# A change to a kernel

A Trainium2 kernel in Tile. Each change is traced through the code before it is run; then its result is given, and at the end why.

## The inputs

From the reference program:

~~~python
D_MODEL = 1024
BATCH = 1
SEQ = 256
DEPTH = 2
D_MLSTM = D_MODEL
N_MLSTM_HEADS = 4
MLSTM_HEAD_DIM = D_MLSTM // N_MLSTM_HEADS
D_CONV = D_MODEL
N_CONV_GROUPS = 8
D_MIX = D_MLSTM + D_CONV
D_IN_PROJ = 2 * D_MLSTM + 2 * D_CONV
MLSTM_CONV_K = 4
CONFORMER_CONV_K = 31
CHUNK = 128
D_FF = 4 * D_MODEL
N_ADA = 6
EPS = 1e-6
DEPTH_2 = 1
MEM_LEN = 256
RMS_EPS = 1e-6
NEG_INF = -1e30
FORCE = 1e6
POOL_WINDOWS = (2, 4, 8, 16)
POOL_GROUPS = len(POOL_WINDOWS)
POOL_GROUP_DIM = D_MODEL // 8
POOL_WIDTH = POOL_GROUPS * POOL_GROUP_DIM
NSA_HEADS = 16
NSA_KV_HEADS = 4
NSA_GROUP = NSA_HEADS // NSA_KV_HEADS
HEAD_DIM = 64
NSA_WIDTH = NSA_HEADS * HEAD_DIM
KV_WIDTH = NSA_KV_HEADS * HEAD_DIM
CMP_LEN = 32
CMP_STRIDE = 16
SEL_BLOCK = 64
N_SELECT = 16
WINDOW = 512
NSA_Q_BLOCK = 64
X_HEADS = 4
X_HEAD_DIM = 128
X_WIDTH = X_HEADS * X_HEAD_DIM
N_BUCKETS = 32
MAX_DISTANCE = 128
PEER_HEADS = 8
N_KEYS = 128
N_EXPERTS = N_KEYS * N_KEYS
PEER_QDIM = 256
PEER_HALF = PEER_QDIM // 2
def setup_inputs(seed=0):
    out = dict(first_inputs(seed))
    for name, value in second_inputs(seed + 1).items():
        if name != "x":
            out[name + "_2"] = value
    return out
def setup_inputs(seed=0):
    import zlib
    import numpy as np
    out = dict(_drawn_inputs(seed))
    spreads = {}
    factors = {'b_conv_m': 5.224,
     'g_mh': 3.716,
     'b_dw': 3.966,
     'g_cn': 2.967,
     'b_cn': 8.0,
     'pe_k_2': 64.0,
     'g_mem_2': 8.0,
     'g_ffn_2': 5.874,
     'rel_bias_2': 3.061,
     'pool_scale_2': 3.895}
    for name, (base, spread) in spreads.items():
        noise = np.random.default_rng([zlib.crc32(name.encode()), seed]).standard_normal(out[name].shape)
        drawn = base * np.exp(spread * noise) if base else spread * noise
        out[name] = __import__('jax').numpy.asarray(drawn.astype(out[name].dtype))
    for name, factor in factors.items():
        out[name] = (out[name] * factor).astype(out[name].dtype)
    return out
~~~

## The kernel

This version passes the check below. Parts that the changes do not touch are left out, as marked.

~~~python
import math
from contextlib import ExitStack
import concourse.bass as bass
import concourse.tile as tile
from concourse import mybir
from concourse._compat import with_exitstack
F32 = mybir.dt.float32
F32R = mybir.dt.float32r
U32 = mybir.dt.uint32
AF = mybir.ActivationFunctionType
OP = mybir.AluOpType
PSUM = bass.MemoryType.PSUM
P = 128
T = 256
D = 1024
KC = 8
L1 = 2
N_B = 101
STORE = 72
EPS = 1e-6
DV = 2
COLS = {}
NCOL = 0
def _cols(*entries):
    global NCOL
    for n, w in entries:
        COLS[n] = (NCOL, w)
        NCOL += w
_cols(("c", 8))
for _l in range(L1):
# ... lines 31 to 35 left out
    if _l == 0:
        EARLY = NCOL
_cols((("w_conv_m", 1), 32), (("w_dv", 1), 31 * DV), (("w_dw", 1), 32 * (8 - DV)), ("g_mix_2", 8),
      ("pool_scale_2", 4), ("g_mem_2", 8), ("g_ffn_2", 8), ("g_final_2", 8))
CONST = {}
NCONST = 0
# ... lines 42 to 44 left out
class Stream:
    RAW, HI, LO = 4, 4, 3
    def __init__(self, nc, pool):
        self.nc, self.pool = nc, pool
        self.units = []
        self.n_dma = self.n_hi = self.n_lo = self.n_use = 0
        self.raw, self.hi, self.lo = {}, {}, {}
        self.sub = nc.vector
    def add(self, ap):
        self.units.append(ap)
    def load(self):
        t = self.pool.tile([P, KC, P], F32, name="wraw", tag="wraw", bufs=self.RAW)
        self.nc.sync.dma_start(t, self.units[self.n_dma])
        self.raw[self.n_dma] = t
        self.n_dma += 1
    def pump(self, ahead=None):
        nc, n = self.nc, len(self.units)
        a_hi, a_lo = (self.HI, self.LO) if ahead is None else (ahead, ahead)
        while True:
            moved = False
            while self.n_dma < n and self.n_dma < self.n_lo + self.RAW:
                self.load()
                moved = True
            i = self.n_hi
            if i < self.n_dma and i < self.n_use + a_hi:
                self.hi[i] = self.pool.tile([P, KC, P], F32R, name="whi", tag="whi", bufs=self.HI)
                nc.scalar.copy(self.hi[i], self.raw[i])
                self.n_hi += 1
                moved = True
            i = self.n_lo
            if i < self.n_hi and i < self.n_use + a_lo:
                self.lo[i] = self.pool.tile([P, KC, P], F32R, name="wlo", tag="wlo", bufs=self.LO)
                self.sub.tensor_tensor(out=self.lo[i], in0=self.raw.pop(i), in1=self.hi[i].bitcast(F32),
                                       op=OP.subtract)
                self.n_lo += 1
                moved = True
            if not moved:
                break
    def next(self):
        self.pump()
        i = self.n_use
        assert i < self.n_lo
        self.n_use += 1
        return self.hi.pop(i), self.lo.pop(i)
@with_exitstack
def build(ctx: ExitStack, tc: tile.TileContext, A, out, stop=None):
    nc = tc.nc
    ctx.enter_context(tc.manual_schedule())
    ADA = 2.8
    ADV = 2.0
    VA = False
    VB = False
    VQ = 0
    BM = 1
    F = (4, 1, 4)
    B = (2, 5, 4, 3, 5, 1)
    V = (4, 1, 3, 4)
    PK = (0,)
    ORD = (1, 0, 2, 3)
    const = ctx.enter_context(tc.tile_pool(name="const", bufs=1))
    wp = ctx.enter_context(tc.tile_pool(name="wp", bufs=1))
    act = ctx.enter_context(tc.tile_pool(name="act", bufs=11))
    sm = ctx.enter_context(tc.tile_pool(name="sm", bufs=2))
    ps = ctx.enter_context(tc.tile_pool(name="ps", bufs=1, space=PSUM))
    dram = ctx.enter_context(tc.tile_pool(name="dram", bufs=1, space=bass.MemoryType.DRAM))
    b1_stack = ExitStack()
    b1 = b1_stack.enter_context(tc.tile_pool(name="b1", bufs=1))
    def big(name, shape=(P, KC, T), dt=F32):
        return act.tile(list(shape), dt, name=name, tag="act")
    def small(name, n=T, bufs=2):
        return sm.tile([P, n], F32, name=name, tag=name, bufs=bufs)
    def mm_bank():
        return ps.tile([P, 512], F32, name="mm", tag="mm", bufs=2)
    def aux_bank():
        return ps.tile([P, 512], F32, name="aux", tag="aux", bufs=2)
    def acc_bank():
        return ps.tile([P, 512], F32, name="acc", tag="acc", bufs=4)
    mm = nc.tensor.matmul
    sc = nc.scalar
    ve = nc.vector
    cols = [const.tile([P, n], F32, name=f"cols{i}") for i, n in enumerate((EARLY, NCOL - EARLY))]
    nc.sync.dma_start(cols[0], A["cols"][:, 0:EARLY])
    def col(name, l=None, i=0, n=1):
        o, w = COLS[(name, l)] if l is not None else COLS[name]
        t, o = (cols[0], o) if o < EARLY else (cols[1], o - EARLY)
        return t[:, o + i:o + i + n]
    x = const.tile([P, KC, T], F32, name="x")
    cst = const.tile([P, NCONST - P], F32, name="cst")
    ident = const.tile([P, P], F32, name="ident")
    nc.sync.dma_start(ident, A["cst"][:, 0:P])
    def load_x():
        nc.sync.dma_start(x, A["xT"])
    def load_consts():
        nc.sync.dma_start(cst, A["cst"][:, P:])
        nc.sync.dma_start(cols[1], A["cols"][:, EARLY:])
    def cc(name, i=0, n=None):
        o, w = CONST[name]
        return cst[:, o - P + i:o - P + i + (n or w)]
    eps = const.tile([P, 1], F32, name="eps")
    nc.gpsimd.memset(eps, EPS)
    ones = {}
    for d in (1, 128, 256):
        ones[d] = const.tile([P, P], F32, name=f"ones{d}")
        nc.gpsimd.memset(ones[d], 1.0 / d)
    table = [None]
    def tab(name):
        if table[0] != name:
            sc.preload_act_table_set(name)
            table[0] = name
    LNEXP, SILU, EXP = "natural_log_exp_and_others", "silu_and_others", "exp_and_others"
    GELU = "gelu_and_others"
    tables = {AF.Ln: (LNEXP,), AF.Exp: (EXP, LNEXP), AF.Tanh: (SILU, EXP, GELU), AF.Silu: (SILU,), AF.Gelu: (GELU,)}
    def actv(o, i, func, **kw):
        if func in tables and table[0] not in tables[func]:
            tab(tables[func][0])
        sc.activation(o, i, func, **kw)
    pending = []
    def flush():
        while pending:
            pending.pop(0)()
    def split_chunk(src, hi, lo):
        sc.copy(hi, src)
        pending.append(lambda: ve.tensor_tensor(out=lo, in0=src, in1=hi.bitcast(F32), op=OP.subtract))
    later = []
    def run_later():
        while later:
            later.pop(0)()
    bgq, fillq = [], []
    credit = [0.0]
    def bg(budget):
        credit[0] += budget
        while bgq and credit[0] > 0:
            try:
                credit[0] -= next(bgq[0]) or 1.0
            except StopIteration:
                bgq.pop(0)
        if not bgq:
            credit[0] = 0.0
    def fill(n):
        while n > 0 and fillq:
            try:
                next(fillq[0])
                n -= 1
            except StopIteration:
                fillq.pop(0)
    def finish(g):
        for _ in g:
            pass
    ws = Stream(nc, wp)
    def three(o, hi, lo, rhs, start, stop):
        xh, xl = rhs
        mm(o, hi, xh, start=start, stop=False)
        mm(o, hi, xl, start=False, stop=False)
        mm(o, lo, xh, start=False, stop=stop)
    def unit(rhs, o, start, stop):
        flush()
        hi, lo = ws.next()
        for k in range(KC):
            three(o, hi[:, k, :], lo[:, k, :], rhs[k], start and k == 0, stop and k == KC - 1)
            if k == 3:
                run_later()
    def unit_pair(rhs, outs):
        flush()
        w = [ws.next() for _ in outs]
        for k in range(KC):
            for o, (hi, lo) in zip(outs, w):
                three(o, hi[:, k, :], lo[:, k, :], rhs[k], k == 0, k == KC - 1)
            if k == 3:
                run_later()
    def pairs(hi, lo):
        return [(hi[:, k, :], lo[:, k, :]) for k in range(KC)]
    def sum_acc(o, sq, k):
        mm(o[:, :T], ones[1], sq, start=k == 0, stop=k == KC - 1)
    def rstd_of(o):
        r = small("rs_r")
        tab(LNEXP)
        actv(r, o[:, :T], AF.Ln, bias=eps, scale=1.0 / D)
        actv(r, r, AF.Exp, scale=-0.5)
        return r
    def sumsq(src):
        o = aux_bank()
        for k in range(KC):
            q = small("sq", bufs=2)
            actv(q, src[:, k, :], AF.Square)
            sum_acc(o, q, k)
        return o
    def modulated(src, o, scale, shift, pump=False):
        r = rstd_of(o)
        fill(F[2])
        hi, lo = big("h_h", dt=F32R), big("h_l", dt=F32R)
        for k in range(KC):
            t = small("ta", bufs=3)
            ve.scalar_tensor_tensor(out=t, in0=src[:, k, :], scalar=scale[:, k:k + 1], in1=r, op0=OP.mult, op1=OP.mult)
            flush()
            if shift is None:
                split_chunk(t, hi[:, k, :], lo[:, k, :])
            else:
                b = shift[:, k:k + 1]
                actv(hi[:, k, :], t, AF.Identity, bias=b)
                pending.append(lambda k=k, t=t, b=b: ve.scalar_tensor_tensor(
                    out=lo[:, k, :], in0=t, scalar=b, in1=hi[:, k, :].bitcast(F32), op0=OP.add, op1=OP.subtract))
            if pump and k < 2:
                ws.pump(k + 1)
            elif k in PK:
                ws.pump()
        return pairs(hi, lo)
    def premod(l, g, isc):
        s = b1.tile([P, KC], F32, name="premod", tag="premod", bufs=2)
        ve.scalar_tensor_tensor(out=s, in0=mods[l][:, isc * 8:isc * 8 + 8], scalar=1.0, in1=col(g, l, n=8),
                                op0=OP.add, op1=OP.mult)
        return s
    def gated(l, g, igt):
        s = b1.tile([P, KC], F32, name="gated", tag="gated", bufs=2)
        ve.tensor_tensor(out=s, in0=mods[l][:, igt * 8:igt * 8 + 8], in1=col(g, l, n=8), op=OP.mult)
        return s
    def sum_squares(o, so, k, st):
        if k == 0:
            st["acc"] = small("sqa", bufs=1)
            tab(LNEXP)
        q = st["acc"] if k == 0 else small("sq", bufs=2)
        actv(q, o, AF.Square)
        if 0 < k < 6:
            nc.gpsimd.tensor_tensor(out=st["acc"], in0=st["acc"], in1=q, op=OP.add)
        if k == 6:
            later.append(lambda: mm(so[:, :T], ones[1], q, start=True, stop=False))
            later.append(lambda: mm(so[:, :T], ones[1], st["acc"], start=False, stop=False))
        if k == 7:
            later.append(lambda: mm(so[:, :T], ones[1], q, start=False, stop=True))
    def evict_y(os, y, k, gcol, so, st):
        for i, o in enumerate(os):
            sum_squares(o, so, k + i, st)
        for i, o in enumerate(os):
            actv(y[:, k + i, :], o, AF.Identity, scale=gcol[:, k + i:k + i + 1])
    def residual(y, so):
        run_later()
        r = rstd_of(so)
        fill(F[0])
        o = aux_bank()
        for k in range(0, KC, 2):
            ts = [small("ta", bufs=3) for _ in range(2)]
            for i, t in enumerate(ts):
                ve.tensor_tensor(out=t, in0=y[:, k + i, :], in1=r, op=OP.mult)
            for i, t in enumerate(ts):
                ve.tensor_tensor(out=x[:, k + i, :], in0=x[:, k + i, :], in1=t, op=OP.add)
                q = small("sq", bufs=2)
                actv(q, x[:, k + i, :], AF.Square)
                sum_acc(o, q, k + i)
            fill(F[1] if k < 6 else 0)
        return o
    tab(SILU)
    csil = const.tile([P, KC], F32, name="csil")
    actv(csil, col("c", n=8), AF.Silu)
    crep = const.tile([P, KC, 32], F32, name="crep")
    ve.tensor_copy(crep, csil[:, :, None].to_broadcast([P, KC, 32]))
    mods = [const.tile([P, 48], F32, name=f"mod{l}") for l in range(L1)]
    def ada(l, part, bank, ahead, eng, vector=False, first=None):
        wt = {}
        def load(n, eng=eng):
            if n < 4:
                wt[n] = big("wada", (P, 2, D))
                eng.dma_start(wt[n], A["w_ada"][l, 2 * n * P:2 * (n + 1) * P, part * D:(part + 1) * D].rearrange(
                    "(a p) d -> p a d", a=2))
        for n in range(ahead):
            load(n, first or eng)
            if ahead == 4:
                yield
        yield ADA
        if vector:
            acc = big("wacc", (P, 2, D))[:, 0, :]
            for n in range(4):
                w = wt.pop(n)
                for a in range(2):
                    c = csil[:, 2 * n + a:2 * n + a + 1]
                    if n + a == 0:
                        ve.tensor_scalar(acc, w[:, a, :], c, None, op0=OP.mult)
                    else:
                        ve.scalar_tensor_tensor(out=acc, in0=w[:, a, :], scalar=c, in1=acc, op0=OP.mult, op1=OP.add)
                    if a:
                        load(n + ahead)
                    yield ADV
        o = bank()
        if vector:
            for g in range(4):
                mm(o[32 * g:32 * g + 32, 0:T], ones[1][:, 0:32], acc[:, g * T:(g + 1) * T], start=True, stop=True,
                   tile_position=(0, 32 * g))
            yield 1.0
        for n in () if vector else range(4):
            w = wt.pop(n)
            for a in range(2):
                for g in range(4):
                    mm(o[32 * g:32 * g + 32, 0:T], crep[:, 2 * n + a, :], w[:, a, g * T:(g + 1) * T],
                       start=n == 0 and a == 0, stop=n == 3 and a == 1, tile_position=(0, 32 * g))
            load(n + ahead)
            yield ADA
        row = b1.tile([P, 512], F32, name="wide", tag="wide", bufs=3)
        sc.copy(row[:, 0:T], o[:, 0:T])
        yield 1.0
        for b in range(2):
            nc.tensor.transpose(o[:, b * P:(b + 1) * P], row[:, b * P:(b + 1) * P], ident)
        m = mods[l][:, part * 8:(part + 1) * 8]
        src = o[:, 0:T].rearrange("p (b g r) -> p g b r", b=2, g=4)[:, :, :, 0]
        ve.tensor_tensor(out=m.rearrange("p (g b) -> p g b", b=2), in0=src,
                         in1=col("b_ada", l, part * 8, 8).rearrange("p (g b) -> p g b", b=2), op=OP.add)
        yield 1.0
    def ada_two(a, b):
        gens = [ada(*n, mm_bank, 4, nc.gpsimd) for n in (a, b)]
        for g in gens:
            for _ in range(5):
                next(g)
        yield
        for n in range(8):
            next(gens[n // 4])
            yield
        for n in range(4):
            next(gens[n % 2], None)
            yield
    rvd = dram.tile([16, 384], F32, name="rvd")
    def bias_rows():
        relx = b1.tile([33, 16], F32, name="relx")
        nc.gpsimd.memset(relx[32:33, :], -1e30)
        nc.sync.dma_start(relx[0:32, :], A["rel"])
        oh = b1.tile([P, 512], F32, name="wide", tag="wide", bufs=3)[0:33, 0:384]
        nc.sync.dma_start(oh, A["buckets"])
        def rest():
            o = mm_bank()
            mm(o[0:16, 0:384], relx, oh, start=True, stop=True)
            rv = b1.tile([P, 512], F32, name="wide", tag="wide", bufs=3)[0:16, 0:384]
            ve.tensor_copy(rv, o[0:16, 0:384])
            nc.gpsimd.dma_start(rvd, rv)
        later.append(rest)
    memo = {}
    def memory_prep():
# ... lines 377 to 390 left out
        for k in range(KC):
            t = small("tb", bufs=3)
            ve.scalar_tensor_tensor(out=t, in0=mt[:, k, :], scalar=col("g_mem_2", i=k), in1=r, op0=OP.mult, op1=OP.mult)
            flush()
            split_chunk(t, hi[:, k, :], lo[:, k, :])
# ... lines 396 to 400 left out
    def memory_keys():
        for c in range(4):
            o = mm_bank()
            hi, lo = ws.next()
            for k in range(KC):
                three(o[:, :T], hi[:, k, :], lo[:, k, :], memo["h"][k], k == 0, k == KC - 1)
                if k % 2:
                    yield
            sc.copy(memo["kv"][:, 0, c, :], o[:, :T])
    def memory_values():
        outs = [mm_bank(), mm_bank()]
        for _ in token_major(memo["h"], outs, 4, 512):
            yield
        for s in range(2):
            sc.copy(memo["kv"][:, 1, 2 * s:2 * s + 2, :].rearrange("p a b -> p (a b)"), outs[s])
    def token_major(rhs, outs, n_units, n):
        per = 1024 // n
        for u in range(n_units):
            hi, lo = ws.next()
            h2 = hi.rearrange("p a b -> p (a b)")
            l2 = lo.rearrange("p a b -> p (a b)")
            for s in range(2):
                for i in range(per):
# ... lines 424 to 426 left out
                    o = outs[s][:, 0:n]
                    mm(o, xh, wh, start=k == 0, stop=False)
                    mm(o, xh, wl, start=False, stop=False)
                    mm(o, xl, wh, start=False, stop=k == KC - 1)
                    if n == 512 or i % 2:
                        yield
    if stop is None or stop < 2:
        for l in range(L1 if stop is None else stop + 1):
            for u in range(54):
                ws.add(A["wA"][l, u])
            if l == 1 and stop is None:
                for u in range(4):
                    ws.add(A["wB"][u])
            for u in range(54, 118):
                ws.add(A["wA"][l, u])
    if stop is None or stop >= 2:
        for u in range(4 if stop is None else 0, N_B):
            ws.add(A["wB"][u])
        for j in range(STORE):
            ws.add(A["pu"][j])
        for j in range(P):
            if j + STORE < P:
                ws.add(A["pu"][j + STORE])
            ws.add(A["pv"][:, j, :].rearrange("i (c d) -> i c d", c=KC))
    apad = [b1.tile([P, 288], F32, name=f"apad{i}") for i in range(DV + 2)]
    xpad = [b1.tile([P, 3 + T], F32, name=f"xpad{i}") for i in range(3)]
    for t in apad + xpad:
        nc.gpsimd.memset(t, 0.0)
    cvd = [dram.tile([D, 288], F32, name=f"cvd{l}") for l in range(L1)]
    def layer(l, xo):
        h = modulated(x, xo, premod(l, "g_pre_mix", 1), mods[l][:, 0:8], l == 0)
        tab(SILU)
        wg = b1.tile([P, 24, 32], F32, name="wg", tag="wg", bufs=1)
        (nc.gpsimd if l else nc.sync).dma_start(wg, A["wg"][l])
        if l == 0:
            bgq.extend(ada(0, n, acc_bank, 2, nc.gpsimd, VA, sc if n == 2 else None) for n in (2, 3))
        win = {}
        order, normed = ORD, []
        load = [c for c2 in order for c in (2 * c2, 2 * c2 + 1) if c >= DV]
        cv = big("cv")
        wdv = b1.tile([P, DV, 31], F32, name="wdv", tag="wdv", bufs=1)
        ve.tensor_scalar(wdv.rearrange("p a b -> p (a b)"), col("w_dv", l, n=31 * DV), 0.5, None, op0=OP.mult)
        def conv_vector():
            for cs in [range(c, min(c + 2, DV)) for c in range(0, DV, 2)]:
                for c in cs:
                    actv(cv[:, c, :], apad[c][:, 0:T], AF.Identity, scale=wdv[:, c, 0:1], bias=col("b_dw", l, c))
                for k in range(1, 31):
                    for c in cs:
                        ve.scalar_tensor_tensor(out=cv[:, c, :], in0=apad[c][:, k:k + T], scalar=wdv[:, c, k:k + 1],
                                                in1=cv[:, c, :], op0=OP.mult, op1=OP.add)
                        yield
        cvg = conv_vector()
        def dv(n):
            for _ in range(n):
                if next(cvg, True):
                    break
        def conv_load():
            if not load:
                return
            c = load.pop(0)
            r = b1.tile([P, 4, 284], F32, name="cwin", tag="cwin", bufs=2)
            src = cvd[l][:, :]
            for j in range(4):
                nc.sync.dma_start(r[32 * j:32 * j + 32],
                                    bass.AP(tensor=src.tensor, offset=src.offset + c * P * 288 + j,
                                            ap=[[288, 32], [32 * 288, 4], [1, 284]]))
            t = b1.tile([P, 32, 32], F32, name="ctap", tag="ctap", bufs=2)
            nc.gpsimd.tensor_tensor(out=t, in0=col("w_dw", l, (c - DV) * 32, 32)[:, :, None].to_broadcast([P, 32, 32]),
                                    in1=cc("diag")[:, None, :].to_broadcast([P, 32, 32]), op=OP.mult)
            win[c] = (r, t)
        def conv31(c):
            o = aux_bank()
            r, t = win.pop(c)
            for k in range(8):
                for g in range(4):
                    mm(o[32 * g:32 * g + 32, 0:T], t[:, g * 8 + k, :], r[:, g, 4 * k:4 * k + T], start=k == 0,
                       stop=k == 7, tile_position=(0, 32 * g))
                if k % 2:
                    yield
            conv_load()
            actv(cv[:, c, :], o[:, 0:T], AF.Identity, bias=col("b_dw", l, c), scale=0.5)
        def conv_norm(c2):
            mu = aux_bank()
# ... lines 510 to 512 left out
            sq = b1.tile([P, 512], F32, name="wide", tag="wide", bufs=3)
# ... lines 514 to 516 left out
            s2 = b1.tile([P, 512], F32, name="wide", tag="wide", bufs=3)
            tab(LNEXP)
            actv(s2, mu, AF.Ln, bias=eps)
            actv(s2, s2, AF.Exp, scale=-0.5)
            ve.tensor_tensor(out=cp2, in0=cp2, in1=s2, op=OP.mult)
            normed.append(c2)
            yield
        for c in range(KC):
            bank = mm_bank if c else aux_bank
            ob, oa = bank(), bank()
            if c == 0:
# ... lines 528 to 547 left out
        def taps(c):
            t = small("ta", bufs=3)
            xm = xms.pop(c)
            actv(t, xm[:, 0:T], AF.Identity, scale=col("w_conv_m", l, c * 4), bias=col("b_conv_m", l, c))
            for k in range(1, 4):
                ve.scalar_tensor_tensor(out=t, in0=xm[:, k:k + T], scalar=col("w_conv_m", l, c * 4 + k), in1=t,
                                        op0=OP.mult, op1=OP.add)
            return t
        def conv4(c, t):
            xc = small("tb", bufs=3)
            actv(xc, t, AF.Silu)
            split_chunk(xc, xch[:, c, :], xcl[:, c, :])
        sz = big("sz")
        hg = b1.tile([P, KC], F32, name="hg", tag="hg", bufs=2)
# ... lines 562 to 597 left out
        vsum = b1.tile([P, 2, 4], F32, name="vsum", tag="vsum", bufs=1)
# ... lines 599 to 618 left out
        def transpose_v(c2):
            o = aux_bank()
            for j in range(2):
                c = 2 * c2 + j
                for s in range(2):
                    nc.tensor.transpose(o[:, j * T + s * P:j * T + (s + 1) * P],
                                        v[:, s, c // 2, (c % 2) * P:(c % 2 + 1) * P], ident)
            ve.tensor_copy(vT[:, 2 * c2:2 * c2 + 2, :].rearrange("p a b -> p (a b)"), o)
# ... lines 627 to 661 left out
        actv(ft, ft, AF.Exp, scale=-1.0)
# ... lines 663 to 666 left out
        def scores(hd):
            so = acc_bank()
            ss.append(so)
            for k in range(2):
                kc = hd * 2 + k
                mm(so[:, 0:T], kk[:, kc, 0:P], q[:, kc, :], start=k == 0, stop=k == 1)
            for k in range(2):
                kc = hd * 2 + k
                mm(so[:, T:384], kk[:, kc, P:], q[:, kc, P:], start=k == 0, stop=k == 1)
        for hd in range(4):
            scores(hd)
        ve.tensor_tensor(out=ft, in0=fg, in1=ft, op=OP.subtract)
        one_row = ones[1][:, 0:1].to_broadcast([P, T])
        ve.tensor_tensor_scan(bcum, one_row, ft, 0.0, op0=OP.mult, op1=OP.add)
        ve.tensor_tensor(out=rr, in0=ig, in1=bcum, op=OP.subtract)
# ... lines 682 to 685 left out
        ve.tensor_tensor_scan(mx, one_row, rr, 0.0, op0=OP.mult, op1=OP.max)
        negm = b1.tile([P, 512], F32, name="wide", tag="wide", bufs=3)[:, 0:384]
        ve.tensor_scalar(negm[:, 0:T], mx, -1.0, None, op0=OP.mult)
        ve.tensor_scalar(negm[:, T:], mx[:, P:], -1.0, None, op0=OP.mult)
        rc = b1.tile([P, 2, 4], F32, name="rc", tag="rc", bufs=1)
        ve.tensor_copy(rc, rT[:, 0:T].rearrange("p (s h r) -> p s h r", s=2, h=4)[:, :, :, 0])
        ve.tensor_tensor(out=emt, in0=bcum, in1=mx, op=OP.add)
        nv = b1.tile([P, 2, 4], F32, name="nv", tag="nv", bufs=1)
# ... lines 694 to 696 left out
        def weights(hd):
            wb = mm_bank()
            mm(wb[:, 0:384], cc("sel_b", hd * P, P), negm, start=True, stop=True)
            w = b1.tile([P, 384], F32, name="mw", tag="mw", bufs=2)
            tab(LNEXP)
            actv(w[:, 0:T], wb[:, 0:T], AF.Exp, bias=rc[:, 0, hd:hd + 1])
            actv(w[:, T:], wb[:, T:384], AF.Exp, bias=rc[:, 1, hd:hd + 1])
            for o in (0, T):
                nc.gpsimd.affine_select(w[:, o:o + P], w[:, o:o + P], pattern=[[1, P]], compare_op=OP.is_ge,
                                        fill=0.0, base=0, channel_multiplier=-1)
            wts.append(w)
        weights(0)
        actv(emt, emt, AF.Exp, scale=-1.0)
        den = mm_bank()
        nsb = big("nsb")
        for hd in range(4):
            for s in range(2):
                ve.tensor_scalar(v[:, s, hd, :], v[:, s, hd, :], nv[:, s, hd:hd + 1], None, op0=OP.add)
            sw = b1.tile([P, 384], F32, name="msw", tag="msw", bufs=2)
# ... lines 716 to 721 left out
            for e in range(2):
                mm(no[:, e * T:(e + 1) * T], v[:, 0, hd, e * P:(e + 1) * P], sw[:, 0:T], start=True, stop=False)
                mm(no[:, e * T + P:(e + 1) * T], v[:, 1, hd, e * P:(e + 1) * P], sw[:, T:], start=False, stop=True)
            mm(den[32 * hd:32 * hd + 32, 0:T], ones[1][:, 0:32], sw[:, 0:T], start=True, stop=False,
               tile_position=(0, 32 * hd))
            mm(den[32 * hd:32 * hd + 32, P:T], ones[1][:, 0:32], sw[:, T:], start=False, stop=True,
               tile_position=(0, 32 * hd))
            sq = b1.tile([P, 512], F32, name="wide", tag="wide", bufs=3)
# ... lines 730 to 737 left out
        ve.tensor_tensor(out=dd, in0=dd, in1=emt, op=OP.max)
        ve.scalar_tensor_tensor(out=dd, in0=dd, scalar=EPS, in1=dd, op0=OP.mult, op1=OP.mult)
        ve.tensor_tensor(out=vv, in0=den[:, T:], in1=dd, op=OP.add)
        ve.tensor_scalar(vv, vv, 1e18, None, op0=OP.min)
        tab(LNEXP)
        actv(vv, vv, AF.Ln)
        actv(vv, vv, AF.Exp, scale=-0.5)
        bg(B[4])
        hmh, hml = big("hm_h", dt=F32R), big("hm_l", dt=F32R)
# ... lines 747 to 759 left out
        tab(SILU)
        if l == 1 and stop is None:
            bgq.append(memory_prep())
        for m in range(KC):
            bg(1)
            while m // 2 not in normed:
                bg(1)
            unit(hm, yo[m], m % 2 == 0, False)
            actv(cv[:, m, :], cv[:, m, :], AF.Silu, bias=col("b_cn", l, m), scale=col("g_cn", l, m))
            split_chunk(cv[:, m, :], ah[:, m, :], al[:, m, :])
            bg(1)
        if l == 0:
            fillq.append(ada_two((0, 5), (1, 1)))
            fill(1)
        elif stop is None:
            fillq.append(memory_keys())
        gc = gated(l, "g_post_mix", 2)
        y = big("y")
        so = aux_bank()
        st = {}
        for m in range(KC):
            unit(pairs(ah, al), yo[m], False, m % 2 == 1)
            bg(1)
            if m % 2:
                evict_y((yo[m - 1], yo[m]), y, m - 1, gc, so, st)
        bg(1000)
        xo = residual(y, so)
        h = modulated(x, xo, premod(l, "g_pre_mlp", 4), mods[l][:, 24:32])
        fill(1000)
        accs = [acc_bank() for _ in range(4)]
        yo = [accs[m // 2][:, (m % 2) * T:(m % 2 + 1) * T] for m in range(KC)]
        so = None
        if l == 0 and stop is None:
            bgq.extend(ada(1, n, aux_bank, 2, nc.gpsimd, True) for n in (0, 4))
        elif l == 1:
            bgq.append(ada(1, 5, aux_bank, 2, nc.gpsimd, True))
        def square(c, o, fh, fl):
            r = small("ta", bufs=3)
            actv(r, o, AF.Relu)
            f = small("tb", bufs=3)
            actv(f, r, AF.Square)
            split_chunk(f, fh[:, c, :], fl[:, c, :])
        for kg in range(4):
            fh, fl = big("f_h", dt=F32R), big("f_l", dt=F32R)
            for c in range(KC):
                if kg == 0 and c < 2:
                    if c == 0:
                        o2 = [aux_bank()[:, :T] for _ in range(2)]
# ... lines 808 to 814 left out
            if kg == 3:
# ... lines 816 to 820 left out
                if l == 0:
                    fillq.append(ada_two((1, 2), (1, 3)))
                    fill(1)
                elif stop is None:
                    fillq.append(memory_values())
            for m in range(KC):
                unit(pairs(fh, fl), yo[m], kg == 0 and m % 2 == 0, kg == 3 and m % 2 == 1)
                bg(1)
                if kg == 3 and m % 2:
                    evict_y((yo[m - 1], yo[m]), y, m - 1, gc, so, st)
        return residual(y, so)
    if stop is None or stop < 2:
        parts = [ada(0, n, mm_bank, 4, nc.sync) for n in (1, 0)]
        for n in range(10):
            next(parts[n // 5])
            if n == 4:
                load_x()
            if n == 7:
                ws.load()
                ws.load()
        load_consts()
        bias_rows()
        ws.pump(0)
        xo = sumsq(x)
        for g in parts:
            finish(g)
        for l in range(L1):
            xo = layer(l, xo)
            fill(1000)
            if stop == l:
                break
    else:
        load_x()
        load_consts()
        bias_rows()
        xo = sumsq(x)
    b1_stack.close()
    if stop is not None and stop < 2:
        nc.sync.dma_start(out, x)
        return
    if stop is not None:
        finish(memory_prep())
        flush()
        finish(memory_keys())
        finish(memory_values())
    wk_stack = ctx.enter_context(ExitStack())
    wk = wk_stack.enter_context(tc.tile_pool(name="wk", bufs=1))
    wcmp = big("wcmp", (P, 2, 16, 64))
    nc.sync.dma_start(wcmp, A["wcmp"])
    pe = wk.tile([P, 2, 16], F32, name="pe")
    nc.sync.dma_start(pe, A["pe"])
    wgrp = wk.tile([P, 4, P], F32, name="wgrp")
    nc.sync.dma_start(wgrp, A["wgrp"])
    src = rvd[:, :]
    tzs = []
    for g2 in range(2):
        tz = big("tz", (P, KC, T))
        nc.sync.dma_start(tz, bass.AP(tensor=src.tensor, offset=src.offset + g2 * 8 * 384,
                                      ap=[[1, P], [384, 8], [1, T]]))
        tzs.append(tz)
    kcz = wk.tile([P, 4, 32], F32, name="kcz")
    nc.gpsimd.memset(kcz, 0.0)
    vcx = wk.tile([P, 2, 4, 32], F32, name="vcx")
    nc.gpsimd.memset(vcx, 0.0)
    vcr = wk.tile([P, 4, 4, 64], F32, name="vcr")
    nc.gpsimd.memset(vcr, 0.0)
    tcm = wk.tile([P, 2, 16, 32], F32, name="tcm")
    nc.gpsimd.memset(tcm, -1e30)
    up, *pa = [wk.tile([P, 16 + T], F32, name=f"up{i}") for i in range(3)]
    for t in (up, *pa):
        nc.gpsimd.memset(t[:, 0:16], 0.0)
    mkv = memo["kv"]
    h = modulated(x, xo, col("g_mix_2", n=8), None)
    tab(EXP)
    kz = big("kz", (P, 4, 512))
    nc.gpsimd.memset(kz, 0.0)
    def tokens(i, outs):
        tok = wk.tile([P, 4, T], F32, name="tok", tag="st", bufs=2)
        for c in range(2):
            for hf in range(2):
                r = slice(64 * hf, 64 * hf + 64)
                sc.copy(tok[0:64, 2 * c + hf, :], outs[c][r, :T])
                sc.copy(tok[64:128, 2 * c + hf, 0:T - 1], outs[c][r, 1:T])
        blk = wk.tile([P, 16, 4, 15], F32, name="blk", tag="pt", bufs=2)
        for l2 in range(0, 16, 8):
# ... lines 906 to 909 left out
    def compress(i, blk):
# ... lines 911 to 915 left out
        for gp in range(2):
            if i == 0:
                for hf in range(2):
                    r = slice(64 * hf, 64 * hf + 64)
                    ve.tensor_copy(kcz[r, 2 * gp + hf, 0:15], o[r, gp * 15:gp * 15 + 15])
            else:
                ve.tensor_copy(vcx[:, gp, :, 0:15], o[:, None, gp * 15:gp * 15 + 15].to_broadcast([P, 4, 15]))
    def spread_vc():
        tr = aux_bank()
        for gp in range(2):
            nc.tensor.transpose(tr[:, gp * P:(gp + 1) * P], vcx[:, gp].rearrange("p a b -> p (a b)"), ident)
        for r in range(4):
            b = slice(32 * r, 32 * r + 32)
            ve.tensor_copy(vcr[b, r].rearrange("p a b -> p (a b)"), tr[b, 0:T])
# ... lines 930 to 937 left out
    bgs = wk.tile([P, 2, 3, 16], F32, name="bgs")
    o = mm_bank()
    unit(h, o[:, :T], True, True)
    bgT = small("ta", bufs=3)
    actv(bgT, o[:, :T], AF.Tanh, scale=0.5)
    def spread_gates():
        tr = aux_bank()
        for t in range(2):
            nc.tensor.transpose(tr[:, t * P:(t + 1) * P], bgT[:, t * P:(t + 1) * P], ident)
        ve.tensor_scalar(bgs.rearrange("p t b h -> p t (b h)"),
                         tr[:, 0:T].rearrange("p (t n) -> p t n", t=2)[:, :, 0:48], 1.0, 0.5, op0=OP.add,
                         op1=OP.mult)
        ve.tensor_scalar(bgs[:, 0, 0, :], bgs[:, 0, 0, :], cc("has"), None, op0=OP.mult)
    later.append(spread_gates)
    q = big("q")
    for c in range(KC):
        o = mm_bank()
        unit(h, o[:, :T], True, True)
        actv(q[:, c, :], o[:, :T], AF.Copy, scale=0.125)
        if c == 0:
            later.append(lambda: compress(1, blk_v))
# ... lines 959 to 964 left out
    pct = wk.tile([P, 4, T], F32, name="pct")
    def cmp_steps(g):
# ... lines 967 to 977 left out
        p = wk.tile([P, 2, 4, 32], F32, name="pc", tag="pc", bufs=2)
        p3 = p.rearrange("p t r c -> p (t r) c")
        ve.tensor_tensor(out=p.rearrange("p t r c -> p t (r c)"), in0=tr[:, 0:T].rearrange("p (t n) -> p t n", t=2),
                         in1=tcm[:, :, 4 * g:4 * g + 4, :].rearrange("p t r c -> p t (r c)"), op=OP.add)
        m = wk.tile([P, 2, 4], F32, name="cm", tag="cm", bufs=2)
        m2 = m.rearrange("p t r -> p (t r)")
        ve.tensor_reduce(m2, p3, axis=mybir.AxisListType.X, op=OP.max)
        ve.tensor_tensor(out=p3, in0=p3, in1=m2[:, :, None].to_broadcast([P, 8, 32]), op=OP.subtract)
# ... lines 986 to 989 left out
        ve.tensor_tensor(out=m, in0=m, in1=bgs[:, :, 0, 4 * g:4 * g + 4], op=OP.mult)
        ve.tensor_tensor(out=p3, in0=p3, in1=m2[:, :, None].to_broadcast([P, 8, 32]), op=OP.mult)
# ... lines 992 to 997 left out
    def cmp_all():
        gens = [cmp_steps(g) for g in range(4)]
        for n in range(7):
            for g in range(3, -1, -1):
                if 0 <= n - g < 4:
                    next(gens[g])
            yield
# ... lines 1005 to 1020 left out
    def cross():
# ... lines 1022 to 1024 left out
        def c1(t, h2):
            if h2 == 0:
                ps_[t] = (wk.tile([P, 4, T], F32, name="xp", tag="st", bufs=2),
                          wk.tile([P, 4], F32, name="xm4", tag="xm4", bufs=2),
                          wk.tile([P, 4], F32, name="xf4", tag="xf4", bufs=2))
# ... lines 1030 to 1040 left out
        def c2(t):
            p, m, f = ps_[t]
            ve.reciprocal(f, f)
            for hd in range(4):
                ve.tensor_scalar(p[:, hd, :], p[:, hd, :], f[:, hd:hd + 1], None, op0=OP.mult)
        def c3(t, h2):
            p = ps_[t][0]
            tr = aux_bank()
            for j in range(2):
                for mb in range(2):
                    nc.tensor.transpose(tr[:, (j * 2 + mb) * P:(j * 2 + mb + 1) * P],
                                        p[:, 2 * h2 + j, mb * P:(mb + 1) * P], ident)
            sc.copy(pt[:, 2 * h2:2 * h2 + 2, :, t * P:(t + 1) * P].rearrange("p a b t -> p (a b) t"),
                    tr.rearrange("p (a t) -> p a t", a=4))
        def c4(hd):
            o = aux_bank()
            for mb in range(2):
                vv = mkv[:, 1].rearrange("p a b -> p (a b)")[:, mb * 512 + hd * P:mb * 512 + (hd + 1) * P]
                mm(o[:, 0:T], vv, pt[:, hd, mb, :], start=mb == 0, stop=mb == 1)
            split_chunk(o[:, 0:T], xo2[0][:, 0, hd, :], xo2[0][:, 1, hd, :])
# ... lines 1061 to 1081 left out
    vt = wk.tile([P, 2, 2, T], F32, name="vt")
# ... lines 1083 to 1092 left out
    def att_scores(u):
# ... lines 1094 to 1096 left out
        st = wk.tile([P, 2, 2, ns], F32, name="st", tag="st", bufs=2)
# ... lines 1098 to 1106 left out
        m = wk.tile([P, 2, 2], F32, name="sm4", tag="sm4", bufs=3)
        m4 = m.rearrange("p i b -> p (i b)")
        ve.tensor_reduce(m4, s4, axis=mybir.AxisListType.X, op=OP.max, negate=True)
        f = wk.tile([P, 2, 2], F32, name="sf4", tag="sf4", bufs=3)
# ... lines 1111 to 1114 left out
    def att_scale(u, st, f):
        g, tch, rp = u
        s4 = st.rearrange("p i b s -> p (i b) s")
        f4 = f.rearrange("p i b -> p (i b)")
        ve.reciprocal(f4, f4)
        hd = g * 4 + rp * 2
        ve.tensor_tensor(out=f, in0=f, in1=bgs[:, tch, 1:3, hd:hd + 2].rearrange("p b h -> p h b"), op=OP.mult)
        for n in range(4):
            ve.tensor_scalar(s4[:, n, :], s4[:, n, :], f4[:, n:n + 1], None, op0=OP.mult)
    def att_transpose(u, st):
        g, tch, rp = u
        nb = 2 if tch else 1
        pt = wk.tile([P, 2 * nb, 2, P], F32, name="pt", tag="pt", bufs=2)
# ... lines 1128 to 1173 left out
    def pool_mix(g, pl):
        o = mm_bank()
        mm(o[:, :T], wgrp[:, g, :], pl, start=True, stop=True)
        t = small("tb", bufs=3)
        actv(t, o[:, :T], AF.Copy, scale=col("pool_scale_2", i=g))
        split_chunk(t, plh[:, g, :], pll[:, g, :])
    for g in range(4):
# ... lines 1181 to 1190 left out
        ve.scalar_tensor_tensor(out=pl, in0=a[:, 16:], scalar=1.0 / w, in1=up[:, 16:], op0=OP.mult,
                                op1=OP.subtract)
        ve.tensor_tensor(out=pl[:, 0:16], in0=a[:, 16:32], in1=cc("rcnt", g * 16, 16), op=OP.mult)
        ve.tensor_tensor(out=pl[:, 0:16], in0=pl[:, 0:16], in1=up[:, 16:32], op=OP.subtract)
        later.append(lambda g=g, pl=pl: pool_mix(g, pl))
        bg(1)
    bgq.append(attention())
    bg(1)
    mg = big("mg")
    def merge(br, c, y):
        o = mm_bank()
        unit(h, o[:, :T], True, True)
        sg = small("sg")
        actv(sg, o[:, :T], AF.Tanh, scale=0.5)
        bg(BM)
        o = mm_bank()
        flush()
        y(o[:, :T], c)
        if br == 0:
            ve.scalar_tensor_tensor(out=mg[:, c, :], in0=sg, scalar=1.0, in1=o[:, :T], op0=OP.add, op1=OP.mult)
        else:
            t = small("ta", bufs=3)
            ve.scalar_tensor_tensor(out=t, in0=sg, scalar=1.0, in1=o[:, :T], op0=OP.add, op1=OP.mult)
            ve.tensor_tensor(out=mg[:, c, :], in0=mg[:, c, :], in1=t, op=OP.add)
    half = {}
    def y_half(rh, rl, key):
        def f(o, c):
            if c % 2 == 0:
                half[key] = ws.next()
            hi, lo = half[key]
            for k in range(4):
                n = (c % 2) * 4 + k
                three(o, hi[:, n, :], lo[:, n, :], (rh[:, k, :], rl[:, k, :]), k == 0, k == 3)
        return f
# ... lines 1225 to 1231 left out
    on = pairs(*onhl)
    mgh, mgl = big("mg_h", dt=F32R), big("mg_l", dt=F32R)
    for c in range(KC):
        merge(1, c, lambda o, c: unit(on, o, True, True))
        split_chunk(mg[:, c, :], mgh[:, c, :], mgl[:, c, :])
    xo = aux_bank()
    def project(c, o):
        ve.scalar_tensor_tensor(out=x[:, c, :], in0=o[:, :T], scalar=0.5, in1=x[:, c, :], op0=OP.mult, op1=OP.add)
        sum_squares(x[:, c, :], xo, c, sst)
    sst = {}
    mgp = pairs(mgh, mgl)
    outs = [mm_bank(), mm_bank()]
    unit_pair(mgp, [o[:, :T] for o in outs])
    for c in range(KC):
        if c < 2:
            o = outs[c]
        else:
            o = mm_bank()
            unit(mgp, o[:, :T], True, True)
        project(c, o)
    run_later()
    if stop == 2:
        nc.sync.dma_start(out, x)
        return
    wk_stack.close()
    pp = ctx.enter_context(tc.tile_pool(name="pp", bufs=1))
    h = modulated(x, xo, col("g_ffn_2", n=8), None)
    sk = big("sk", (P, 16, P))
    nc.sync.dma_start(sk, A["sk"])
    iota = pp.tile([P, P], F32, name="iota")
    nc.gpsimd.iota(iota, pattern=[[1, P]], base=0, channel_multiplier=0, allow_small_or_imprecise_dtypes=True)
    sv = pp.tile([P, 2, 16, 16], F32, name="sv")
    iu = pp.tile([P, 2, 16, 16], U32, name="iu")
    icol, jcol, gcol = [pp.tile([P, T], F32, name=n) for n in ("icol", "jcol", "gcol")]
    def top16(src, val, idx):
        w = pp.tile([P, T], F32, name="tk", tag="tk", bufs=2)[:, 0:src.shape[-1]]
        ve.max(val[:, 0:8], src)
        ve.max_index(idx[:, 0:8], val[:, 0:8], src)
        ve.match_replace(w, val[:, 0:8], src, -3e38)
        ve.max(val[:, 8:16], w)
        ve.max_index(idx[:, 8:16], val[:, 8:16], w)
    def keys(grp, t, bank):
        for i in range(4):
            hp = grp * 4 + i
            top16(bank[:, i * P:(i + 1) * P], sv[:, t, hp, :], iu[:, t, hp, :])
            yield 1.7
    def route(t):
        X = mybir.AxisListType.X
        fi = pp.tile([P, 16, 16], F32, name="fi", tag="fi", bufs=1)
        ve.tensor_copy(fi, iu[:, t])
        cand = pp.tile([P, 8, 16, 16], F32, name="cand", tag="st8", bufs=2)
        s2 = sv[:, t].rearrange("p (h s) k -> p h s k", s=2)
        f2 = fi.rearrange("p (h s) k -> p h s k", s=2)
        ve.tensor_tensor(out=cand, in0=s2[:, :, 0, :, None].to_broadcast([P, 8, 16, 16]),
                         in1=s2[:, :, 1, None, :].to_broadcast([P, 8, 16, 16]), op=OP.add)
        best = pp.tile([P, 8, 16], F32, name="best", tag="best", bufs=1)
        pos = pp.tile([P, 2, 8, 16], U32, name="pos", tag="pos", bufs=1)
# ... lines 1289 to 1294 left out
        pf = pp.tile([P, 2, 8, 16], F32, name="pf", tag="pf", bufs=1)
        ve.tensor_copy(pf, pos)
        top = pp.tile([P, 8], F32, name="top", tag="top", bufs=1)
        ve.tensor_copy(top, best[:, :, 0])
        ve.tensor_tensor(out=best, in0=best, in1=top[:, :, None].to_broadcast([P, 8, 16]), op=OP.subtract)
        actv(best, best, AF.Exp)
        sm8 = pp.tile([P, 8], F32, name="sm8", tag="sm8", bufs=1)
        ve.tensor_reduce(sm8, best, axis=X, op=OP.add)
        ve.reciprocal(sm8, sm8)
        ve.tensor_tensor(out=best, in0=best, in1=sm8[:, :, None].to_broadcast([P, 8, 16]), op=OP.mult)
        yield 2.0
        dst = [best.rearrange("p h k -> p (h k)")]
        for s in range(2):
            eq = pp.tile([P, 8, 16, 16], F32, name="eq", tag="st8", bufs=2)
# ... lines 1309 to 1324 left out
    NB = 4
    KBUD, UBUD, WCOST = 2.6, 2.6, 1.2
    wd = dram.tile([16, P, P * 16], F32, name="wd")
    def onehots(b):
        oa = pp.tile([P, NB, P], F32, name="oa", tag="oa", bufs=2)
        ob = pp.tile([P, NB, P], F32, name="ob", tag="ob", bufs=2)
        for i in range(NB):
            t = b * NB + i
            ve.tensor_scalar(oa[:, i, :], iota, icol[:, t:t + 1], None, op0=OP.is_equal)
            ve.tensor_scalar(ob[:, i, :], iota, jcol[:, t:t + 1], gcol[:, t:t + 1], op0=OP.is_equal, op1=OP.mult)
        return oa, ob
    wts = {}
    def load_w(jb):
        w = pp.tile([P, 16, 8, 16], F32, name="wt", tag="st8", bufs=2)
        nc.sync.dma_start(w.rearrange("p g j t -> p g (j t)"),
                          wd[:, :, jb * 128:(jb + 1) * 128].rearrange("g p n -> p g n"))
        wts[jb] = w
    def weights():
        nxt = onehots(0)
        stg = None
        for b in range(T // NB):
# ... lines 1346 to 1351 left out
            if b % 4 == 0:
                stg = pp.tile([P, P, 16], F32, name="stg", tag="st8", bufs=2)
# ... lines 1354 to 1358 left out
    ws.sub = nc.gpsimd
    gens = []
    for grp in range(4):
        while any(g.gi_frame is not None for g in gens[:max(0, 2 * grp - 2)]):
# ... lines 1363 to 1370 left out
            def score(i=i, hp=hp, qc=qc, banks=banks):
                for t in range(2):
                    mm(banks[t][:, i * P:(i + 1) * P], qc[:, t * P:(t + 1) * P], sk[:, hp, :], start=True, stop=True)
            later.append(score)
            bg(KBUD)
        def select(grp=grp, banks=banks):
            for t in range(2):
                g = keys(grp, t, banks[t])
                gens.append(g)
                bgq.append(g)
# ... lines 1381 to 1383 left out
    def slot(j):
        j %= STORE
        return store[j // 8][:, j % 8, :]
    def u_unit(j):
        o = mm_bank()
        unit(h, o[:, :T], True, True)
        return o
# ... lines 1391 to 1395 left out
    ws.sub = nc.vector
    def weighted(j):
        if j % 8 == 0 and j // 8 + 1 < 16:
            load_w(j // 8 + 1)
        w = wts[j // 8][:, :, j % 8, :]
        g = small("ta", bufs=3)
        ve.tensor_tensor(out=g.rearrange("p (a b) -> p a b", a=16), in0=slot(j).rearrange("p (a b) -> p a b", a=16),
                         in1=w, op=OP.mult)
        return g
    def split(g):
        gh = pp.tile([P, T], F32R, name="gh", tag="gh", bufs=2)
        gl = pp.tile([P, T], F32R, name="gl", tag="gl", bufs=2)
        split_chunk(g, gh, gl)
        flush()
        return gh, gl
# ... lines 1411 to 1426 left out
    xo = aux_bank()
# ... lines 1428 to 1439 left out
        ve.scalar_tensor_tensor(out=x[:, c, :], in0=x[:, c, :], scalar=col("g_final_2", i=c), in1=r, op0=OP.mult,
                                op1=OP.mult)
        if c % 2:
            nc.sync.dma_start(out[:, c - 1:c + 1, :], x[:, c - 1:c + 1, :])
def layout(inp):
    import numpy as np
    f = {k: np.asarray(v) for k, v in inp.items()}
    def colmat(v, w):
        return v.reshape(w, P).T
    def actT(v):
        return v.reshape(T, KC, P).transpose(2, 1, 0)
    cols = np.zeros((P, NCOL), np.float32)
    def put(name, l, a):
        o, w = COLS[(name, l)] if l is not None else COLS[name]
        cols[:, o:o + w] = a
# ... lines 1455 to 1471 left out
    def putc(name, a):
        o, w = CONST[name]
        cst[:, o:o + w] = a
# ... lines 1475 to 1481 left out
    def tiles(w):
        K, M = w.shape
        return w.reshape(K // P, P, M // P, P).transpose(2, 1, 0, 3)
# ... lines 1485 to 1510 left out
    def kvc(i):
        return w2[:, o_kv + 256 * i:o_kv + 256 * (i + 1)]
    def rows(w, n):
        return w.reshape(w.shape[0] * n // 1024 // P, 1024 // n, P, n).transpose(0, 2, 1, 3).reshape(-1, P, KC, P)
    def halves(w):
        t = tiles(w)
        return t.reshape(4, 2, P, 4, P).transpose(0, 2, 1, 3, 4).reshape(4, P, KC, P)
# ... lines 1518 to 1553 left out
def kernel(**inputs):
# ... lines 1555 to 1559 left out
    aps = {n: nc.dram_tensor(n, a.shape, mybir.dt.from_np(a.dtype), kind="ExternalInput").ap()
           for n, a in arrays.items()}
    out = nc.dram_tensor("out", (P, KC, T), F32, kind="ExternalOutput").ap()
# ... lines 1563 to 1567 left out
~~~

## The check

Each version is built for the chip and then run in the instruction-level simulator with its race detector on. The run must end, and the outputs must be finite and agree with the reference within bounds. A version can fail by a data race, a semaphore race, a deadlock, NaN or inf, wrong values, a read of memory that it has not written, or a refusal by the build. The simulator fills memory that was never written with NaN and refuses most reads of bytes that still belong to an earlier tile. Tile gives a tile its slot at its first write; tiles of one tag take their slots in the order in which the code first writes them, while other ready work may be reordered; a deadlock over slots is found when the kernel is built.

## Change 1, to the kernel above

~~~diff
--- before.py
+++ after.py
@@ -228,14 +228,22 @@
             actv(q, src[:, k, :], AF.Square)
             sum_acc(o, q, k)
         return o
-    def modulated(src, o, scale, shift, pump=False):
-        r = rstd_of(o)
-        fill(F[2])
+    def modulated(src, r, scale, shift, between=None):
         hi, lo = big("h_h", dt=F32R), big("h_l", dt=F32R)
-        for k in range(KC):
-            t = small("ta", bufs=3)
-            ve.scalar_tensor_tensor(out=t, in0=src[:, k, :], scalar=scale[:, k:k + 1], in1=r, op0=OP.mult, op1=OP.mult)
+        ts = []
+        for k in range(KC + 2):
+            if k < KC:
+                t = small("ta", bufs=3)
+                ve.scalar_tensor_tensor(out=t, in0=src[:, k, :], scalar=scale[:, k:k + 1], in1=r, op0=OP.mult,
+                                        op1=OP.mult)
+                ts.append(t)
             flush()
+            if k == 1 and between:
+                between()
+            if k < 2 and between or k >= KC and not between:
+                continue
+            k -= 2 if between else 0
+            t = ts[k]
             if shift is None:
                 split_chunk(t, hi[:, k, :], lo[:, k, :])
             else:
@@ -243,9 +251,7 @@
                 actv(hi[:, k, :], t, AF.Identity, bias=b)
                 pending.append(lambda k=k, t=t, b=b: ve.scalar_tensor_tensor(
                     out=lo[:, k, :], in0=t, scalar=b, in1=hi[:, k, :].bitcast(F32), op0=OP.add, op1=OP.subtract))
-            if pump and k < 2:
-                ws.pump(k + 1)
-            elif k in PK:
+            if k in PK:
                 ws.pump()
         return pairs(hi, lo)
     def premod(l, g, isc):
@@ -453,13 +459,14 @@
     for t in apad + xpad:
         nc.gpsimd.memset(t, 0.0)
     cvd = [dram.tile([D, 288], F32, name=f"cvd{l}") for l in range(L1)]
-    def layer(l, xo):
-        h = modulated(x, xo, premod(l, "g_pre_mix", 1), mods[l][:, 0:8], l == 0)
+    def layer(l, r, between):
+        h = modulated(x, r, premod(l, "g_pre_mix", 1), mods[l][:, 0:8], between)
         tab(SILU)
         wg = b1.tile([P, 24, 32], F32, name="wg", tag="wg", bufs=1)
         (nc.gpsimd if l else nc.sync).dma_start(wg, A["wg"][l])
         if l == 0:
             bgq.extend(ada(0, n, acc_bank, 2, nc.gpsimd, VA, sc if n == 2 else None) for n in (2, 3))
+            next(bgq[0])
         win = {}
         order, normed = ORD, []
         load = [c for c2 in order for c in (2 * c2, 2 * c2 + 1) if c >= DV]
@@ -784,7 +791,9 @@
                 evict_y((yo[m - 1], yo[m]), y, m - 1, gc, so, st)
         bg(1000)
         xo = residual(y, so)
-        h = modulated(x, xo, premod(l, "g_pre_mlp", 4), mods[l][:, 24:32])
+        r = rstd_of(xo)
+        fill(F[2])
+        h = modulated(x, r, premod(l, "g_pre_mlp", 4), mods[l][:, 24:32])
         fill(1000)
         accs = [acc_bank() for _ in range(4)]
         yo = [accs[m // 2][:, (m % 2) * T:(m % 2 + 1) * T] for m in range(KC)]
@@ -842,10 +851,14 @@
         bias_rows()
         ws.pump(0)
         xo = sumsq(x)
-        for g in parts:
-            finish(g)
+        finish(parts[0])
+        r = rstd_of(xo)
+        def between():
+            ws.pump(2)
+            finish(parts[1])
         for l in range(L1):
-            xo = layer(l, xo)
+            xo = layer(l, r, None if l else between)
+            r = rstd_of(xo)
             fill(1000)
             if stop == l:
                 break
@@ -853,7 +866,7 @@
         load_x()
         load_consts()
         bias_rows()
-        xo = sumsq(x)
+        r = rstd_of(sumsq(x))
     b1_stack.close()
     if stop is not None and stop < 2:
         nc.sync.dma_start(out, x)
@@ -890,7 +903,7 @@
     for t in (up, *pa):
         nc.gpsimd.memset(t[:, 0:16], 0.0)
     mkv = memo["kv"]
-    h = modulated(x, xo, col("g_mix_2", n=8), None)
+    h = modulated(x, r, col("g_mix_2", n=8), None)
     tab(EXP)
     kz = big("kz", (P, 4, 512))
     nc.gpsimd.memset(kz, 0.0)
@@ -1255,7 +1268,7 @@
         return
     wk_stack.close()
     pp = ctx.enter_context(tc.tile_pool(name="pp", bufs=1))
-    h = modulated(x, xo, col("g_ffn_2", n=8), None)
+    h = modulated(x, rstd_of(xo), col("g_ffn_2", n=8), None)
     sk = big("sk", (P, 16, P))
     nc.sync.dma_start(sk, A["sk"])
     iota = pp.tile([P, P], F32, name="iota")
~~~

### Trace

1. The diff, in its order.
 - `modulated` takes a finished `r` (tag `rs_r`, 2 buffers) instead of the sum bank. It loops `range(KC + 2)`, keeps its `ta` tiles (3 buffers) in `ts`, and calls `between()` at k = 1. With `between`, chunk k-2 is consumed at trip k.
 - The pump test loses its `pump` branch; `if k in PK` remains, with `PK = (0,)`.
 - `layer(l, r, between)` passes both on. Layer 0 adds `next(bgq[0])`, which touches `act` slots through `wada`.
 - The second `modulated` in `layer` gets `rstd_of(xo)` and `fill(F[2])` beforehand.
 - The driver finishes `parts[0]`, makes `r`, and defines `between` as `ws.pump(2)` plus `finish(parts[1])`. After each layer it makes `r` before `fill(1000)`.
 - The stop path and the last two `modulated` calls get an `r`.

2. Are the modulation inputs written before they are read? `parts` is built for n in (1, 0). `premod(l, "g_pre_mix", 1)` reads `mods[0][:, 8:16]`, written by `parts[0]`, which `finish(parts[0])` completes. The shift `mods[0][:, 0:8]` is written by `parts[1]`, finished in `between()` at k = 1. Its first reader is the `actv(hi[:, k, :], t, AF.Identity, bias=b)` at k = 2. The order of writers and readers is right.

3. Does the early `r` survive? `rs_r` has 2 buffers. Layer 0's `r` is read only in its first `modulated`; the next ones come from `residual` and from the new `r = rstd_of(xo)`. After layer 0, `r` passes over `fill(1000)`, which runs `ada_two`, whose printed lines use no `rs_r`. After layer 1 the remaining filler is `memory_values`, which uses none either. `sm` outlives `b1_stack.close()`. In the stop path `memory_prep` is partly left out, but stop is None in the check. This closes.

4. Does `next(bgq[0])` run out of `act` slots? The tag has 11. The two `parts` loaded 4 `wada` each, 8 in all; `h_h` and `h_l` make 10; `ada(0, 2, ..., 2)` loads 2, making 12. The twelfth takes a slot of `parts[0]`, whose matmuls are already emitted. With `ahead` = 2 the generator stops at `yield ADA`, before it asks for a bank. This closes.

5. Does the weight stream hold? `ws.pump(0)` brings four raw tiles. `between` calls `ws.pump(2)`: hi 0, 1 and lo 0, 1, then raw 4 and 5 into the slots freed by lo 0 and 1. At chunk 0 `ws.pump()` goes on to hi 3 and lo 2. With `n_use` = 0 no hi or lo slot is reused. This closes.

6. Now the `ta` tiles in layer 0, by hand, three slots. The vector lines matter:
 `ve.scalar_tensor_tensor(out=t, in0=src[:, k, :], ...)`, then `flush()`, and later `pending.append(lambda ...: ve.scalar_tensor_tensor(out=lo[:, k, :], in0=t, ...))`.
 - k = 0: t0 is written, slot 0. `flush()` finds nothing of this loop. `k < 2 and between` continues.
 - k = 1: t1 is written, slot 1. `between()` runs; continue.
 - k = 2: t2 is written, slot 2. `flush()` is empty. The chunk index becomes 0: the scalar engine writes `hi[:, 0, :]` from t0, and the subtraction for `lo[:, 0, :]`, which also reads t0, goes into `pending`. `ws.pump()` follows; `pump` never calls `flush`.
 - k = 3: t3 is created and its writing instruction is emitted. Only after it does `flush()` emit the `lo` instruction of chunk 0.

7. Which slot does t3 get? Slots 0, 1 and 2 hold t0, t1 and t2. t1 and t2 have not been read at all yet, so the only candidate is t0's slot. Its release depends on every accessor of t0, and the last one is the `lo` instruction of chunk 0. That instruction stands after t3's write on the same engine: both are issued through `ve`.

8. Could `hi`'s reader on the scalar engine be enough? No: the lambda binds `t=t`, so it reads t0 itself with `in0=t`. Could a `flush()` come in between? From the append at trip 2 to t3's write at trip 3 the code runs only `ws.pump()`, `small` and the vector write. No flush is there.

9. How did the old loop stand? At trip k it wrote t_k, then flushed the `lo` of chunk k-1. Two tiles were live at the write, and the next took the third slot; t_k reused t_{k-3}, whose `lo` had been emitted at trip k-2. The delay of two trips brings the need to four slots: t_k, t_{k-1}, t_{k-2}, and t_{k-3} with its pending `lo`. `bufs=3` was left.

10. Is waiting for a release that is emitted later always fatal? The passing code has such a case in `unit_pair`: the second `ws.next()` pumps hi i+4 into the slot of hi i, before the matmuls that read hi i are emitted. There the waiter sits on the scalar queue and the release comes from TensorE, so no cycle forms. Here waiter and releaser are on one queue. The Trainium skill's PSUM page gives the VectorE queue as strict FIFO, so a t3 write that waits ahead of the `lo` instruction blocks it for ever.

11. Could the scheduler place the `lo` instruction before t3's write? It does not depend on t3, so a free list scheduler could. But the build begins with `ctx.enter_context(tc.manual_schedule())`, which indicates that the written order of each engine is kept. How firmly that mode holds the order is not printed; this is the one doubt left. If the order is kept, the cycle exists on every run, at trip 3 of layer 0's first `modulated`.

12. Do the calls without `between` share it? There chunk k is consumed in its own trip, and at trip k+1 `flush()` emits its `lo` after t_{k+1}. Two tiles are live, as before. Trips 8 and 9 only flush and continue. `ts` keeps only Python references. These calls close.

13. Weighing. Data order, `rs_r`, the `act` slots and the weight stream hold. The one fault is the slot cycle in `ta`: t3 needs t0's slot, and t0's last reader stands behind t3 on the vector queue. It comes before any wrong number could. The forecast is a deadlock over slots, reported at the build; only a reordering within the vector engine would avoid it.

Verdict before the run: it deadlocks (chance of passing: 24 in 100).

### Result

The version deadlocked.

~~~text
DeadlockException: Deadlock detected!
Tile ta_284 (needed by I-285, InstTensorScalarPtr from kernel.py::237) is waiting for a slot of tag 'ta' (without tag= or offset=, a tile's tag is its name) of pool 'sm' (bufs=3); all of that tag's slots are held by ta_219, ta_221, ta_273.
Tile wraw_325 (needed by I-326, InstDMACopy from kernel.py::57) is waiting for a slot of tag 'wraw' (without tag= or offset=, a tile's tag is its name) of pool 'wp' (bufs=4); all of that tag's slots are held by wraw_146, wraw_227, wraw_233, wraw_280.
If the tiles on a line above must be live at the same time, raise bufs= for their tag or give some of them another tag.
  line 1576, in kernel: with tile.TileContext(nc) as tc:
~~~

## Trying a fix

Steps 6 and 7 found it: `ta_219`, `ta_221`, `ta_273` are t0 to t2, and I-285 writes t3, `ta_284`. `wraw_325` likely waits behind that same vector queue. Flushing before the write when `between` is set frees t0's slot without a fourth buffer.

~~~diff
--- before.py
+++ after.py
@@ -234,4 +234,6 @@
         for k in range(KC + 2):
             if k < KC:
+                if between:
+                    flush()
                 t = small("ta", bufs=3)
                 ve.scalar_tensor_tensor(out=t, in0=src[:, k, :], scalar=scale[:, k:k + 1], in1=r, op0=OP.mult,
~~~

At trip 3 the `lo` instruction of chunk 0 is now emitted before t3 is written, and each later trip repeats this, so three `ta` slots suffice. That instruction waits only for `hi`, which the scalar engine writes from data already emitted. No space is added, and calls without `between` keep their order. The remaining risk is a second fault hidden by the first, in the longer overlap of `act` slots or in left-out lines. Chance of passing: 86 in 100.

The patched version passed the check.

The patched version passed, though it was not run on a chip. The patch cures the fault: three `ta` slots already require t0's `lo` instruction before t3's write, so no needless order comes in. It keeps the two-trip delay and gives up only a write of t3 ahead of that subtraction, which a fourth buffer would allow. Calls without `between` needed no mending. The run does not test which instruction blocked `wraw_325` by itself.

## Why change 1 failed

A tile's first write waits for a slot when all of its tag's slots are held, and a slot comes free only after its tile's last accessor. When, for each of those slots, that accessor is written later on the same engine, whose written order is kept, it can never run. The rule comes from the way Tile gives out slots and from the written order that the engine keeps.

In the passing kernel at the top three slots sufficed, because each t was consumed in its own trip and its `lo` was flushed one trip later.

On a chip. The build stops while the instructions are being ordered, so no program exists and nothing reaches a chip.

The trace in hindsight. Steps 6 and 7 decided it, and they hold. The doubt in step 11, whether the scheduler might put the `lo` instruction ahead of t3's write, is settled: it did not. Step 5 credits `ws.pump(0)` with four raw tiles, though the two `ws.load()` calls before it loaded the first two and it loads only raw 2 and 3. It also leaves out raw 6, loaded after lo 2; the second line of the message likely shows the next raw tile waiting for lo 3, behind the same block. Step 3's closing on `memory_values` leaned on `token_major`, partly left out. The patched version passed, so no second fault was hidden from the check.

To carry over. When a loop's consumption is delayed and its last reader sits in a list flushed after the next tile's write, count at each write the tile being written and the tiles whose readers are not yet emitted, deferred readers included, against `bufs`. A count above `bufs` deadlocks when, for every held tile of the tag, a missing reader stands behind the write on its queue, whose written order is kept, or waits for it through other engines; if one held tile's missing readers are on another engine and do not depend on the waiting write, the write is only delayed, as in step 10. With the flush after the write, a delay of one trip fits three slots here and a delay of two needs four; with a flush before the write, a delay of two fits three.
